# A change to a kernel

A Trainium2 kernel in raw Bass. Each change is traced through the code before it is run; then its result is given, and at the end why.

## The inputs

From the reference program:

~~~python
D_MODEL = 1024
BATCH = 1
SEQ = 512
DEPTH = 1
N_HEADS = 8
N_KV_HEADS = 2
HEAD_DIM = 64
Q_PER_KV = N_HEADS // N_KV_HEADS
ROT_DIM = HEAD_DIM // 4
ROPE_THETA = 500000.0
CMP_LEN = 32
CMP_STRIDE = 16
CMP_HIDDEN = 256
SLC_LEN = 64
SLC_TOPK = 16
WINDOW = 512
Q_BLOCK = 128
ATTN_WIDTH = N_HEADS * HEAD_DIM
KV_WIDTH = N_KV_HEADS * HEAD_DIM
SSM_WIDTH = 512
SSM_GROUP = 16
SSM_GROUPS = SSM_WIDTH // SSM_GROUP
SSM_STATE = 64
SSM_CHUNK = 128
D_FF = 2816
CONV_WIDTH = 3
EPS = 1e-6
NEG_INF = -1e30
FORCE_SCORE = 1e4
IN_SIZES = (ATTN_WIDTH, KV_WIDTH, KV_WIDTH, KV_WIDTH, KV_WIDTH, KV_WIDTH, KV_WIDTH,
            3 * N_HEADS, SSM_WIDTH, D_MODEL, D_MODEL)
IN_OFFSETS = tuple(int(v) for v in np.cumsum(IN_SIZES)[:-1])
D_IN = int(sum(IN_SIZES))
kernel_name = "hybrid_nsa_s5_convffn_block"
~~~

The reference program's inputs, by name, type and shape:

~~~text
x: float32 [1, 512, 1024]
positions: int32 [1, 512]
norm_mix: float32 [1, 1024]
w_in: float32 [1, 1024, 3864]
cmp_k_pe: float32 [1, 32, 64]
cmp_k_w1: float32 [1, 2048, 256]
cmp_k_w2: float32 [1, 256, 64]
cmp_v_pe: float32 [1, 32, 64]
cmp_v_w1: float32 [1, 2048, 256]
cmp_v_w2: float32 [1, 256, 64]
ssm_a_re: float32 [1, 32, 64]
ssm_a_im: float32 [1, 32, 64]
ssm_b_re: float32 [1, 32, 64, 16]
ssm_b_im: float32 [1, 32, 64, 16]
ssm_c_re: float32 [1, 32, 16, 64]
ssm_c_im: float32 [1, 32, 16, 64]
ssm_d: float32 [1, 512]
ssm_log_dt: float32 [1, 32]
ssm_w_glu: float32 [1, 512, 512]
w_proj_a: float32 [1, 512, 1024]
w_proj_b: float32 [1, 512, 1024]
w_out: float32 [1, 1024, 1024]
norm_ffn: float32 [1, 1024]
w_up: float32 [1, 1024, 5632]
conv_w: float32 [1, 3, 5632]
conv_b: float32 [1, 5632]
w_down: float32 [1, 2816, 1024]
norm_final: float32 [1024]
~~~

## The kernel

This version passes the check below. Parts that the changes do not touch are left out, as marked.

~~~python
from contextlib import ExitStack
import math
import numpy as np
import concourse.bass as bass
from concourse import mybir
from concourse.alu_op_type import AluOpType as ALU
ACT = mybir.ActivationFunctionType
F32 = mybir.dt.float32
F32R = mybir.dt.float32r
BF16 = mybir.dt.bfloat16
I32 = mybir.dt.int32
AX = mybir.AxisListType.X
P = 128
T = 512
D = 1024
KT = D // P
NQT = T // P
HD = 64
NKV = 2
REP = 4
NCMP = 31
NCP = 32
DFF = 2816
UPC = DFF // P
NSSM = 512
G = 32
GH = 16
NST = 64
TC = 8
NC = T // TC
NP = G // 2
HP = NP // 2
EPS = 1e-6
NEG = -1e30
RING = 4
TWO_PI = 2 * math.pi
# ... lines 37 to 39 left out
MAGIC = 1.5 * 2 ** 23
LN2H = float(np.float32(355.0 / 512.0))
LN2L = float(np.float32(math.log(2) - 355.0 / 512.0))
U_V = 0
U_KC, U_VC = 3, 4
U_U = 5
U_W1K = (9, 11, 13, 15)
U_W1V = (17, 19, 20, 22)
U_KSL, U_KWN = 10, 12
U_Q = (14, 16, 18, 21)
U_G = 23
U_GLU = 39
U_M = 41
U_O = 49
U_UP = 57
U_DN = 101
NU = 125
VN = 256 + 24
CST = {}
PRE = {}
LATE = {}
def _columns(table, names):
    at = 0
    for name, n in names:
        table[name] = (at, at + n)
        at += n
    return at
N_CST = _columns(CST, [("ident", P), ("perm", P), ("causal", P), ("cadd", NQT * 64), ("c01", NQT * 64),
                       ("freq", 1), ("eye16", GH)])
N_PRE = _columns(PRE, [("ldt", NP), ("are", NP), ("aim", NP), ("bre", NP * GH), ("bim", NP * GH),
                       ("cre", NP * GH), ("cim", NP * GH), ("w2k", 2 * HD), ("w2v", 2 * HD),
                       ("pek", 16), ("pev", 16), ("d", G)])
N_LATE = _columns(LATE, [("gmix", KT), ("gffn", KT), ("gfin", KT), ("cw", 2 * UPC * 3), ("cb", 2 * UPC)])
class Count:
    def __init__(self, eng, sem, start=0):
        self.eng, self.sem, self.n, self.reg, self.per, self.at = eng, sem, start, None, 0, 0
    def inc(self, ins):
        ins.then_inc(self.sem, 1)
        self.n += 1
        return ins
    def wait(self, back=0):
        value = self.n - back
        self.eng.wait_ge(self.sem, value if self.reg is None else self.reg * self.per + value)
    def step(self, ins):
        self.inc(ins)
        self.wait()
    def enter(self, reg, per):
        self.reg, self.per, self.at = reg, per, self.n
    def leave(self, times):
        assert self.n - self.at == self.per, (self.n - self.at, self.per)
        self.n = self.at + self.per * times
        self.reg = None
def build(nc, wst, xT, cst_d, pre_d, late_d, pos_d, outT):
    with ExitStack() as ctx:
        def at(name, shape, dt, offset):
            return nc.alloc_sbuf_tensor_at(name, shape, dt, offset=offset)
        def sem(name):
            return ctx.enter_context(nc.semaphore(name))
        K = 1024
# ... lines 99 to 108 left out
        epsc = at("epsc", [P, 1], F32, B0 + 101 * K + 512)
        R0 = B0 + 102 * K
        q32 = at("q32", [P, REP, T], F32, R0)
        ksh = at("ksh", [P, 2, NKV, T], F32R, R0 + 8 * K)
        ksl = at("ksl", [P, 2, NKV, T], F32R, R0 + 16 * K)
        vst = at("vst", [P, NQT, 2 * NKV, P], F32R, R0 + 24 * K)
        kch = at("kch", [P, NKV, NCP], F32R, R0 + 32 * K)
        kcl = at("kcl", [P, NKV, NCP], F32R, R0 + 32 * K + 256)
        vcs = at("vcs", [2 * NCP, NKV, P], F32R, R0 + 32 * K + 512)
        gt = at("gt", [P, NQT, 24], F32, R0 + 33 * K + 512)
        identb = at("identb", [P, P], BF16, R0 + 34 * K)
        maskb = at("maskb", [P, P], BF16, R0 + 34 * K + 256)
        R1 = R0 + 34 * K + 512
        pre = at("pre", [P, N_PRE], F32, R1)
        cosT = at("cosT", [P, T], F32, R1 + 6 * K)
        sinT = at("sinT", [P, T], F32, R1 + 8 * K)
        xr = at("xr", [P, 2, T], F32, R1 + 10 * K)
        rt = at("rt", [P, 2, T], F32, R1 + 14 * K)
        x2 = at("x2", [P, NKV, T], F32, R1 + 18 * K)
        fl32 = at("fl32", [P, 16, NKV, NCMP], F32, R1 + 26 * K)
        flh = at("flh", [P, 16, NKV, NCMP], F32R, R1 + 30 * K)
        fll = at("fll", [P, 16, NKV, NCMP], F32R, R1 + 34 * K)
        kcs = at("kcs", [P, NCMP], F32, R0 + 33 * K + 896)
        g32 = at("g32", [P, 2, NKV, NCMP], F32, R1 + 38 * K)
        sm = at("sm", [P, 32, NP], F32, R1 + 38 * K + 512)
        pw = at("pw", [P, 2, TC + 1, NP], F32, R1 + 40 * K + 512)
        bbar = at("bbar", [P, 2, NP, GH], F32, R1 + 24 * K)
        bb = at("bb", [P, 2, 2, NP, GH], F32, R1 + 42 * K - 256)
        ltab = at("ltab", [P, 2, HP, TC + 1, GH], F32, R1 + 46 * K - 256)
        ttab = at("ttab", [P, 2, HP, P], F32, R1 + 55 * K - 256)
        vre = at("vre", [P, 2, HP, NC], F32, R1 + 63 * K - 256)
        uin = at("uin", [P, 2 * HP, NC], F32, R1 + 67 * K + 256)
        rtab = at("rtab", [P, 2, HP, NC], F32, R1 + 18 * K)
        w2t = at("w2t", [P, 2, HP, P], F32, B0)
        ksb = at("ksb", [GH, 2 * HP, P], F32, B0)
        mtab = at("mtab", [P, 2 * HP, P], F32, B0 + 8 * K)
        atmp = at("atmp", [P, HP * (TC + 1) * GH], F32, R1 + 63 * K - 256)
        xs = at("xs", [P, 2, 2, HP, NC], F32, R1 + 55 * K - 256)
        ysb = at("ysb", [P, 2 * HP, NC], F32, R1 + 26 * K)
        uperm = at("uperm", [P, 2, TC, NC], F32, R1 + 10 * K)
        posi = at("posi", [P, T], I32, R1 + 22 * K)
        bank = [ctx.enter_context(nc.psum_tensor(f"bank{i}", [P, 512], F32)) for i in range(8)]
        u_scr = nc.dram_tensor("u_scr", (NSSM, TC, NC), F32, kind="Internal").ap()
        y_scr = nc.dram_tensor("y_scr", (NSSM, TC, NC), F32, kind="Internal").ap()
        def psum(i, *dims):
            v = bank[i][:]
            if not dims:
                return v
            n = int(np.prod(dims))
            names = "abcd"[:len(dims)]
            return v[:, 0:n].rearrange(f"p ({' '.join(names)}) -> p {' '.join(names)}",
                                       **dict(zip(names, dims)))
        def c(name, rows=slice(None)):
            return cst[rows, CST[name][0]:CST[name][1]]
        def pr(name, rows=slice(None)):
            return pre[rows, PRE[name][0]:PRE[name][1]]
        def lt(name):
            return late[:, LATE[name][0]:LATE[name][1]]
# ... lines 167 to 171 left out
        sq_ok, ss_ok = sem("sq_ok"), sem("ss_ok")
        var_ok, sd_ok = sem("var_ok"), sem("sd_ok")
        ones_ok, zero_ok = sem("ones_ok"), sem("zero_ok")
        h_ok, hh_ok, hl_ok = sem("h_ok"), sem("hh_ok"), sem("hl_ok")
        dve, act, pool = sem("dve"), sem("act"), sem("pool")
        ang_ok, trig_ok = sem("ang_ok"), sem("trig_ok")
        rope_ok = sem("rope_ok")
        bf_ok = sem("bf_ok")
        v_hi, v_lo = sem("v_hi"), sem("v_lo")
        out_ok = sem("out_ok")
        fl_ok, flh_ok, fll_ok = sem("fl_ok"), sem("flh_ok"), sem("fll_ok")
        gelu_ok = sem("gelu_ok")
        vc_ok = sem("vc_ok")
        cmp_ok, cmpe_ok = sem("cmp_ok"), sem("cmpe_ok")
        perm_ok, roped = sem("perm_ok"), sem("roped")
        kh_ok, kl_ok = sem("kh_ok"), sem("kl_ok")
        u_put = [sem(f"u_put{i}") for i in range(4)]
        u_get = sem("u_get")
        w2_ok, tr_ok, t_ok = sem("w2_ok"), sem("tr_ok"), sem("t_ok")
        l_ok, kk_ok, kse_ok, kd_ok = sem("l_ok"), sem("kk_ok"), sem("kse_ok"), sem("kd_ok")
        m_in = sem("m_in")
        vm_ok, ve_ok, xs_ok = sem("vm_ok"), sem("ve_ok"), sem("xs_ok")
        ym_ok, ye_ok, y_put, y_in = sem("ym_ok"), sem("ye_ok"), sem("y_put"), sem("y_in")
        FEAT = [U_KC, U_VC] + [U_U + i for i in range(4)]
        FEAT += [U_KSL, U_KWN] + list(U_Q)
        place = {u: n for n, u in enumerate(FEAT)}
        rope_place = {u: n for n, u in enumerate([U_KSL, U_KWN] + list(U_Q))}
        ROPE_CMP = 4
        P_AT = (0, 128, 384, 768)
        S_AT = ((2, 384), (3, 0), (2, 0), (1, 0))
        PT_AT = ((4, 0), (5, 0), (6, 0), (5, 384))
        PS_AT = (0, 512, 1024, 896)
        BANKS = ((3,), (2, 0), (1,))
        yah = at("yah", [P, REP, T], F32R, R1)
        yal = at("yal", [P, REP, T], F32R, R1 + 8 * K)
        qs = at("qs", [P, NKV, T], F32R, R1 + 16 * K)
        prob = at("prob", [P, 1280], F32, R1 + 20 * K)
# ... lines 209 to 216 left out
        pctl = at("pctl", [2 * NCP, T], F32R, B0 + 12 * K)
        nmx, sums, scale = small[:, 0:4], small[:, 4:8], small[:, 8:12]
        cmx, csum = small[:, 16:24], small[:, 24:32]
        signal = at("signal", [P, 8], F32, B0 + 101 * K + 576)
# ... lines 221 to 265 left out
        def tail_sync(sp):
            for o in range(KT):
                sp.wait_ge(fin_ok, o + 1)
                sp.dma_start(outT[:, o, :], x32[:, o]).then_inc(out_put, 16)
            sp.wait_ge(out_put, 16 * KT)
        def tail_pe(pe, ready, three):
            M = nc.tensor
# ... lines 273 to 279 left out
            with pe.Fori(0, REP, 1) as r:
                def gates_part(j, part):
                    s = (U_G + j) % RING
                    if part == 0:
                        pe.wait_ge(w_lo, r * 4 + (U_G + j + 1))
                        pe.wait_ge(g_ok, r * 4 + (j + 1))
                    for k in range(4 * part, 4 * part + 4):
                        ins = three(psum(0), wh[:, s, k], wl[:, s, k], hh[:, k], hl[:, k], k == 0, k == KT - 1)
                    if part:
                        ins.then_inc(w_used, 1)
# ... lines 290 to 325 left out
                def values_product(i):
# ... lines 327 to 336 left out
                    if b:
                        pe.wait_ge(pch_ok, r * 2 + 2)
                        pe.wait_ge(pcl_ok, r * 2 + 2)
                        M.matmul(psum(7), vcs[:, kv], pcth[:], start=False, stop=False)
                        M.matmul(psum(7), vcs[:, kv], pctl[:], start=False, stop=True).then_inc(o_ok, 1)
                gates_part(0, 0)
                scores(0)
# ... lines 344 to 400 left out
            pe.wait_ge(acc_ok, 1)
            M.matmul(psum(7), ones[:], acc[:], start=True, stop=True).then_inc(ss2_ok, 1)
            pe.wait_ge(glus_ok, 4)
            with pe.Fori(0, UPC // 2, 1) as b:
# ... lines 405 to 426 left out
            pe.wait_ge(acc_ok, 2)
            M.matmul(psum(7), ones[:], acc3[:], start=True, stop=True).then_inc(ss2_ok, 1)
        def tail_act(a, prep, c_hi):
            A = nc.scalar
# ... lines 431 to 433 left out
            def prep_next(base, j, reg, per):
                u = base + j + RING
                a.wait_ge(w_in[u % RING], reg * (16 * per // RING) + 16 * (u // RING + 1))
                a.wait_ge(w_used, reg * per + (u - RING + 1))
                A.activation(wh[:, u % RING], wf[:, u % RING], ACT.Copy).then_inc(w_hi, 1)
            with a.Fori(0, REP, 1) as r:
                def exps(i):
                    for n, tiles in enumerate(BANKS):
                        a.wait_ge(mx_ok, r * 12 + (3 * i + n + 1))
                        for t in tiles:
                            bk, at_ = S_AT[t]
                            w_ = P * (t + 1)
                            A.activation(prob[:, P_AT[t]:P_AT[t] + w_], psum(bk)[:, at_:at_ + w_], ACT.Exp,
                                         bias=nmx[:, t:t + 1], scale=1.0, accum_out=sums[:, t:t + 1]).then_inc(e_ok, 1)
                def his(i):
                    for n in range(3):
                        a.wait_ge(pt_ok, r * 12 + (3 * i + n + 1))
                        if i == 1 and n == 2:
                            for half in range(2):
                                A.activation(pcth[:, 256 * half:256 * half + 256],
                                             psum(6)[64 * half:64 * half + 64, 256:512], ACT.Copy).then_inc(pch_ok, 1)
                        w_ = 256 if n == 2 else 512
                        A.activation(pth[:, 512 * n:512 * n + w_], psum(4 + n)[:, 0:w_], ACT.Copy).then_inc(pth_ok, 1)
                def gate_raw(j):
                    prep_next(U_G, j, r, 4)
                    A.activation(graw[:, bass.ds(r * 4 + j, 1), :].rearrange("p a b -> p (a b)"), psum(0),
                                 ACT.Copy).then_inc(g_ok, 1)
                def out_lo(kv):
                    a.wait_ge(o_ok, r * 2 + (kv + 1))
                    a.wait_ge(o_free, r * 2 + (kv + 1))
                    A.activation(olo[0:HD], psum(7)[HD:P], ACT.Copy).then_inc(ol_ok, 1)
                for kv in range(NKV):
                    rows = slice(64 * kv, 64 * kv + 64)
# ... lines 467 to 488 left out
            for i in range(4):
                A.activation(yg[:, i].rearrange("p (c j) -> p j c", j=TC), yraw[:, i],
                             ACT.Gelu_apprx_tanh).then_inc(ygelu, 1)
                a.wait_ge(ygelu, i + 1)
                A.activation(ygh[:, i], yg[:, i], ACT.Copy).then_inc(ygh_ok, 1)
            def gate_sigmoids(blocks):
                for n in blocks:
                    A.activation(graw[:, n:n + KT + 1:KT, :], graw[:, n:n + KT + 1:KT, :],
                                 ACT.Sigmoid).then_inc(sg_ok, 1)
# ... lines 498 to 500 left out
            for n in range(4):
# ... lines 502 to 510 left out
                a.wait_ge(yb_ok, n + 1)
                A.activation(ybh[:, n], yb[:, n % 2], ACT.Copy).then_inc(ybh_ok, 1)
            gate_sigmoids(range(3, KT))
            with a.Fori(0, (U_UP - U_M) // RING, 1) as b:
# ... lines 515 to 518 left out
            with a.Fori(0, UPC // 2, 1) as b:
                for p_ in range(2):
# ... lines 521 to 525 left out
                    A.activation(gth[:, bass.ds(b * 2 + p_, 1), :].rearrange("p a b -> p (a b)"), sl[:],
                                 ACT.Copy).then_inc(gh_ok, 1)
            with a.Fori(0, (NU - U_DN - RING) // RING, 1) as b:
                for j in range(RING):
# ... lines 530 to 532 left out
        def tail_dve(v, own, tt, ts, stt):
            V = nc.vector
            v.wait_ge(ym_ok, 2)
            v.wait_ge(ye_ok, 4)
            def flat2(ap):
                return ap.rearrange("p a b -> p (a b)")
# ... lines 539 to 542 left out
            with v.Fori(0, REP, 1) as r:
                own.enter(r, 52)
                def maxima(i):
                    for n, tiles in enumerate(BANKS):
# ... lines 547 to 549 left out
                        for t in tiles:
                            bk, at_ = S_AT[t]
                            w_ = P * (t + 1)
                            own.inc(V.tensor_reduce(small[:, 36 + t:37 + t], psum(bk)[:, at_:at_ + w_], AX, ALU.max))
                        own.wait()
                        for m, t in enumerate(tiles):
                            ins = V.tensor_scalar(nmx[:, t:t + 1], small[:, 36 + t:37 + t], -1.0, None, ALU.mult)
# ... lines 557 to 573 left out
                def los(i):
                    for n in range(3):
                        v.wait_ge(pth_ok, r * 12 + (3 * i + n + 1))
                        cols = slice(512 * n, 512 * n + (256 if n == 2 else 512))
                        V.tensor_tensor(ptl[:, cols], psum(4 + n)[:, 0:cols.stop - cols.start],
                                        pth[:, cols].bitcast(F32), ALU.subtract).then_inc(ptl_ok, 1)
                    if i == 1:
                        v.wait_ge(pch_ok, r * 2 + 2)
                        for half in range(2):
                            cols = slice(256 * half, 256 * half + 256)
                            V.tensor_tensor(pctl[:, cols], psum(6)[64 * half:64 * half + 64, 256:512],
                                            pcth[:, cols].bitcast(F32), ALU.subtract).then_inc(pcl_ok, 1)
                def head_out(kv):
                    v.wait_ge(ol_ok, r * 2 + (kv + 1))
                    V.tensor_tensor(y32[64 * kv:64 * kv + 64], psum(7)[0:HD], olo[0:HD], ALU.add).then_inc(o_free, 1)
                def flat4(x_):
                    return x_[:].rearrange("p a b c -> p (a b c)")
# ... lines 591 to 598 left out
                own.step(V.tensor_reduce(cmx, pc8, AX, ALU.max))
                V.tensor_tensor(pc8, pc8, cmx.unsqueeze(2).to_broadcast([P, 8, NCP]), ALU.subtract).then_inc(cm_ok, 1)
                scaled(0)
                v.wait_ge(ec_ok, r + 1)
# ... lines 603 to 607 left out
                tt(c4, c4, gt[:, :, bass.ds(r * 2, 2)], ALU.mult)
                V.tensor_tensor(pc8, pc8, csum.unsqueeze(2).to_broadcast([P, 8, NCP]), ALU.mult).then_inc(pc_ok, 1)
                los(0)
                maxima(1)
# ... lines 612 to 635 left out
            with v.Fori(0, 2, 1) as b:
                own.enter(b, 12)
                for j in range(4):
# ... lines 639 to 641 left out
                    for i in range(2):
                        own.inc(V.tensor_tensor(mt[:, j % 2, i], psum(4 + 2 * (j % 2) + i),
                                                flat2(graw[:, bass.ds(b * 4 + (8 * i + j), 1), :]), ALU.mult))
                    own.wait()
                    V.tensor_tensor(mt[:, j % 2, 0], mt[:, j % 2, 0], mt[:, j % 2, 1], ALU.add).then_inc(mg_ok, 1)
                    v.wait_ge(mg_ok, b * 4 + (j + 3))
# ... lines 648 to 669 left out
            def inverse_rms(n, tmp):
                v.wait_ge(ss2_ok, n)
                V.tensor_scalar(tmp[:, 0], psum(7), 1.0 / D, EPS, ALU.mult, ALU.add).then_inc(var2_ok, 1)
                v.wait_ge(sd2_ok, n)
                own.step(V.reciprocal(rs[:], tmp[:, 1]))
                tt(tmp[:, 2], rs[:], rs[:], ALU.mult)
                tt(tmp[:, 2], tmp[:, 2], tmp[:, 0], ALU.mult)
                ts(tmp[:, 2], tmp[:, 2], -0.5, ALU.mult, 1.5, ALU.add)
                tt(rs[:], rs[:], tmp[:, 2], ALU.mult)
# ... lines 679 to 727 left out
            def load(u, s, back):
                if back is not None:
                    sp.wait_ge(w_lo, back)
                sp.dma_start(wf[:, s], wst[u]).then_inc(w_in[s], 16)
# ... lines 732 to 746 left out
            def split(s, hi, used):
                g.wait_ge(w_hi, hi)
                if used is not None:
                    g.wait_ge(w_used, used)
                nc.gpsimd.tensor_tensor(wl[:, s], wf[:, s], wh[:, s].bitcast(F32),
                                        ALU.subtract).then_inc(w_lo, 1)
# ... lines 753 to 762 left out
        def _(a):
# ... lines 764 to 769 left out
            def prep(u):
                a.wait_ge(w_in[u % RING], 16 * (u // RING + 1))
                if u >= RING:
                    a.wait_ge(w_used, u - RING + 1)
                c_hi.inc(nc.scalar.activation(wh[:, u % RING], wf[:, u % RING], ACT.Copy))
# ... lines 775 to 782 left out
            a.wait_ge(var_ok, 1)
            nc.scalar.activation(rt[:, 1], rt[:, 0], ACT.Sqrt).then_inc(sd_ok, 1)
            for k in range(KT):
                a.wait_ge(h_ok, k + 1)
                nc.scalar.activation(hh[:, k], x32[:, k], ACT.Copy).then_inc(hh_ok, 1)
            a.wait_ge(ang_ok, 1)
            for n in range(2):
                nc.scalar.activation(rt[:, n], rt[:, n], ACT.Sin).then_inc(trig_ok, 1)
            def values():
                a.wait_ge(w_used, 3)
                for t in range(NQT):
                    nc.scalar.activation(vst[:, t, :, 0:HD], psum(2 + t)[:, 0:256].rearrange("p (c d) -> p c d", d=HD),
                                         ACT.Copy)
                    nc.scalar.activation(gt[:, t, :], psum(2 + t)[:, 256:VN], ACT.Sigmoid).then_inc(v_hi, 1)
            def stack(n):
                if n:
                    a.wait_ge(fl_ok, 1)
                for kv in range(NKV):
                    src = psum(n % 2)[64 * kv:64 * kv + 64, :]
                    nc.scalar.activation(x2[0:64, kv, :], src, ACT.Copy)
                    ins = nc.scalar.activation(x2[64:128, kv, 0:T - 1], src[:, 1:T], ACT.Copy)
                c_out.inc(ins)
            def feature_done(u):
                a.wait_ge(w_used, u + 1)
            def u_block(i):
                n = place[U_U + i]
                if i >= 2:
                    a.wait_ge(u_put[i - 2], 16)
                c_out.step(nc.scalar.activation(uperm[:, i % 2], psum(n % 2)[:].rearrange("p (c j) -> p j c", j=TC),
                                                ACT.Copy))
                a.dma_start(u_scr[P * i:P * i + P], uperm[:, i % 2]).then_inc(u_put[i], 16)
            def rope_block(u):
                m = rope_place[u]
                if m < 2:
                    a.wait_ge(u_put[2 + m], 16)
                else:
                    a.wait_ge(roped, m - 1)
                c_out.inc(nc.scalar.activation(xr[:, m % 2], psum(place[u] % 2), ACT.Copy))
            def flat_hi(n):
                a.wait_ge(fl_ok, n + 1)
                if n:
                    a.wait_ge(w_used, U_W1K[3] + 1)
                nc.scalar.activation(flh[:], fl32[:], ACT.Copy).then_inc(flh_ok, 1)
            def keys(b):
                a.wait_ge(roped, b + 1)
                for kv in range(NKV):
                    for half in range(2):
                        ins = nc.scalar.activation(ksh[64 * half:64 * half + 64, b, kv, :],
                                                   rt[64 * kv:64 * kv + 64, 1, :], ACT.Copy)
                        ins.then_inc(kh_ok, 1)
            def u_load(hf):
                for i in range(2 * hf, 2 * hf + 2):
                    a.wait_ge(u_put[i], 16)
                if hf:
                    a.wait_ge(ym_ok, 1)
                for m in range(TC):
                    a.dma_start(uin[GH * m:GH * m + GH],
                                u_scr.rearrange("(g h) j c -> h j g c", h=GH)[:, TC - 1 - m, 16 * hf:16 * hf + 16, :]
                                ).then_inc(u_get, 16)
            def turned(n):
                a.wait_ge(tr_ok, n + 1)
                if n == 2:
                    a.wait_ge(ym_ok, 1)
                for i in range(2):
                    nc.scalar.activation(ttab[:, n % 2, 4 * i:4 * i + 4, :].rearrange("p a b -> p (a b)"),
                                         psum(3 + i), ACT.Copy).then_inc(t_ok, 1)
            def toeplitz(hf):
                a.wait_ge(kse_ok, hf + 1)
                if hf:
                    a.wait_ge(ym_ok, 1)
                else:
                    a.wait_ge(zero_ok, 4)
                for m in range(TC):
                    j = TC - 1 - m
                    a.dma_start(mtab[GH * m:GH * m + GH, :, GH * j:P],
                                ksb[:, :, 0:GH * (TC - j)]).then_inc(m_in, 16)
            def sums(hf):
                a.wait_ge(vm_ok, hf + 1)
                a.wait_ge(l_ok, hf + 1)
                for i in range(2):
                    nc.scalar.activation(vre[:, i].rearrange("p a b -> p (a b)"), psum(3 + i),
                                         ACT.Copy).then_inc(ve_ok, 1)
            def y_store(hf):
                a.wait_ge(ym_ok, hf + 1)
                if hf:
                    a.wait_ge(y_put, 16 * TC)
                else:
                    a.wait_ge(fll_ok, 2)
                for i in range(2):
                    ins = nc.scalar.activation(ysb[:, 8 * i:8 * i + 8, :].rearrange("p a b -> p (a b)"),
                                               psum(3 + i), ACT.Copy)
                    ins.then_inc(ye_ok, 1)
                a.wait_ge(ye_ok, 2 * hf + 2)
                for j in range(TC):
                    a.dma_start(y_scr.rearrange("(g h) j c -> h j g c", h=GH)[:, j, 16 * hf:16 * hf + 16, :],
                                ysb[GH * j:GH * j + GH]).then_inc(y_put, 16)
            def gelu(n):
                a.wait_ge(w_used, (U_W1V if n else U_W1K)[3] + 1)
                if n:
                    a.wait_ge(cmp_ok, 1)
                for i in range(2):
                    nc.scalar.activation(g32[:, i].rearrange("p a b -> p (a b)"), psum(6 + i)[:, 0:62],
                                         ACT.Gelu_apprx_tanh).then_inc(gelu_ok, 1)
            def kcmp_out():
                a.wait_ge(cmp_ok, 1)
                nc.scalar.activation(kcs[:], psum(5)[:, 0:NCMP], ACT.Copy).then_inc(cmpe_ok, 1)
            def kcmp_hi():
                a.wait_ge(roped, ROPE_CMP + 1)
                a.wait_ge(zero_ok, 3)
                for kv in range(NKV):
                    for half in range(2):
                        nc.scalar.activation(kch[64 * half:64 * half + 64, kv, 0:NCMP],
                                             rt[64 * kv:64 * kv + 64, 1, 0:NCMP], ACT.Copy).then_inc(kh_ok, 1)
            def vcmp_hi():
                a.wait_ge(cmp_ok, 2)
                a.wait_ge(zero_ok, 3)
                for kv in range(NKV):
                    nc.scalar.activation(vcs[NCP * kv:NCP * kv + NCMP, kv, 0:HD],
                                         psum(5)[NCP * kv:NCP * kv + NCMP, 0:HD], ACT.Copy).then_inc(cmpe_ok, 1)
            after = {
                2: [values],
                3: [lambda: stack(0), lambda: flat_hi(0)],
                4: [lambda: stack(1)],
                5: [lambda: u_block(0)], 6: [lambda: u_block(1)], 7: [lambda: u_block(2), lambda: u_load(0)],
                8: [lambda: u_block(3)],
                10: [lambda: rope_block(U_KSL)],
                12: [lambda: rope_block(U_KWN), lambda: turned(0), lambda: keys(0)],
                14: [lambda: rope_block(U_Q[0]), lambda: turned(1), lambda: keys(1)],
                15: [lambda: gelu(0), lambda: flat_hi(1)],
                16: [lambda: rope_block(U_Q[1])],
                17: [lambda: sums(0), kcmp_out],
                18: [lambda: rope_block(U_Q[2]), lambda: toeplitz(0)],
                20: [kcmp_hi, lambda: y_store(0), lambda: u_load(1), lambda: turned(2)],
                21: [lambda: rope_block(U_Q[3]), lambda: turned(3)],
                22: [lambda: gelu(1)],
            }
            for v in range(U_G):
                if v in after:
                    feature_done(v)
                    for f in after[v]:
                        f()
                prep(v + RING)
            sums(1)
            vcmp_hi()
            toeplitz(1)
            y_store(1)
            tail_act(a, prep, c_hi)
        @block.vector
        def _(v):
            own = Count(v, dve)
            V = nc.vector
            def tt(o, x, y, op):
                own.step(V.tensor_tensor(o, x, y, op))
            def ts(o, x, s1, op1, s2=None, op2=None):
                if op2 is None:
                    own.step(V.tensor_scalar(o, x, s1, None, op1))
                else:
                    own.step(V.tensor_scalar(o, x, s1, s2, op1, op2))
            def stt(o, x, s1, op1, y, op2):
                own.step(V.scalar_tensor_tensor(out=o, in0=x, scalar=s1, in1=y, op0=op1, op1=op2))
            names = ["dt", "ar", "th", "k", "r", "e", "t0", "t1", "s", "co", "c1", "sn", "cs", "gr", "gi", "fr", "fi",
                     "den", "rho"] + [f"u{2 ** i}{x}" for i in range(6) for x in "ri"]
            S = {n: sm[:, i, :] for i, n in enumerate(names)}
            assert len(names) <= 32
            def horner(o, x, coefs):
                ts(o, x, coefs[0], ALU.mult)
                for c_ in coefs[1:]:
                    stt(o, o, c_, ALU.add, x, ALU.mult)
            v.wait_ge(pre_in, 16)
            f = [1.0 / math.factorial(i) for i in range(12)]
            exp_c = [f[8], f[7], f[6], f[5], f[4], f[3], f[2], f[1]]
            ts(S["t0"], pr("ldt"), -150.0, ALU.max, 130.0, ALU.min)
            ts(S["k"], S["t0"], 1.0 / math.log(2), ALU.mult, MAGIC, ALU.add)
            ts(S["k"], S["k"], MAGIC, ALU.subtract)
# ... lines 957 to 983 left out
            def h_lo(k):
                v.wait_ge(hh_ok, k + 1)
                c_hl.inc(V.tensor_tensor(hl[:, k], x32[:, k], hh[:, k].bitcast(F32), ALU.subtract))
# ... lines 987 to 991 left out
            h_lo(KT - 1)
            c_hl.wait()
            v.wait_ge(pos_in, 16)
            v.wait_ge(cst_in, 16)
# ... lines 996 to 1003 left out
            tt(rt[:, 1], rt[:, 1], rt[:, 0], ALU.max)
            V.tensor_scalar(rt[:, 1], rt[:, 1], -1.0, math.pi / 2, ALU.mult, ALU.add).then_inc(ang_ok, 1)
            v.wait_ge(trig_ok, 2)
            stt(sinT[:], rt[:, 0], 2.0, ALU.mult, rt[:, 1], ALU.mult)
# ... lines 1008 to 1015 left out
            def flat(n):
                v.wait_ge(out_ok, n + 1)
                if n:
                    v.wait_ge(fll_ok, 1)
                pe = pr("pev" if n else "pek").unsqueeze(2).to_broadcast([P, 16, NCMP])
                for kv in range(NKV):
                    span = x2[:, kv, :]
                    src = bass.AP(tensor=span.tensor, offset=span.offset, ap=[list(span.ap[0]), [2, 16], [16, NCMP]])
                    (c_fl if kv else own).step(V.tensor_tensor(fl32[:, :, kv, :], src, pe, ALU.add))
            def flat_lo(n):
                v.wait_ge(flh_ok, n + 1)
                V.tensor_tensor(fll[:], fl32[:], flh[:].bitcast(F32), ALU.subtract).then_inc(fll_ok, 1)
# ... lines 1028 to 1063 left out
            def square(zr, zi, xr_, xi):
                tt(S["t0"], xr_, xr_, ALU.mult)
                tt(S["t1"], xi, xi, ALU.mult)
                stt(zi, xr_, 2.0, ALU.mult, xi, ALU.mult)
                tt(zr, S["t0"], S["t1"], ALU.subtract)
# ... lines 1069 to 1078 left out
            def power(lo, hi, by):
                n = hi - lo + 1
                xr_, xi = pw[:, 0, lo:hi + 1, :], pw[:, 1, lo:hi + 1, :]
                br, bi = (pw[:, i, by, :].unsqueeze(1).to_broadcast([P, n, NP]) for i in range(2))
                zr, zi = pw[:, 0, lo + by:hi + by + 1, :], pw[:, 1, lo + by:hi + by + 1, :]
                tt(prod[:, 0:n], xi, bi, ALU.mult)
                tt(zr, xr_, br, ALU.mult)
                tt(zr, zr, prod[:, 0:n], ALU.subtract)
                tt(prod[:, 0:n], xi, br, ALU.mult)
                tt(zi, xr_, bi, ALU.mult)
                tt(zi, zi, prod[:, 0:n], ALU.add)
# ... lines 1090 to 1102 left out
            for e in range(2):
                rows = slice(64 * e, 64 * e + 64)
                own.step(V.tensor_copy(bb[rows, :, e], bbar[rows]))
            def cplx(dst_r, dst_i, pr_, pi_, qr, qi, tmp, negate=False, last=own):
                tt(dst_r, pr_, qr, ALU.mult)
                tt(tmp, pi_, qi, ALU.mult)
                tt(dst_r, dst_r, tmp, ALU.subtract)
                tt(dst_i, pr_, qi, ALU.mult)
                tt(tmp, pi_, qr, ALU.mult)
                if negate:
                    last.step(V.scalar_tensor_tensor(out=dst_i, in0=dst_i, scalar=-1.0, in1=tmp, op0=ALU.mult,
                                                     op1=ALU.subtract))
                else:
                    last.step(V.tensor_tensor(dst_i, dst_i, tmp, ALU.add))
            def input_table(hf):
                pairs = slice(HP * hf, HP * hf + HP)
                if hf:
                    v.wait_ge(m_in, 16 * TC)
                tmp = atmp[:, 0:HP * TC * GH].rearrange("p (a b c) -> p a b c", a=HP, b=TC)
                w = [w2t[:, i].rearrange("p a (b c) -> p a b c", b=TC) for i in range(2)]
                pq = [pw[:, i, 0:TC, pairs].rearrange("p k a -> p a k").unsqueeze(3).to_broadcast([P, HP, TC, GH])
                      for i in range(2)]
                q = [bbar[:, i, pairs, :].unsqueeze(2).to_broadcast([P, HP, TC, GH]) for i in range(2)]
                cplx(w[0], w[1], pq[0], pq[1], q[0], q[1], tmp, last=c_w2)
            def output_table(hf):
                pairs = slice(HP * hf, HP * hf + HP)
                if hf:
                    v.wait_ge(ym_ok, 1)
                tmp = atmp[:, 0:HP * (TC + 1) * GH].rearrange("p (a b c) -> p a b c", a=HP, b=TC + 1)
                pq = [pw[:, i, :, pairs].rearrange("p k a -> p a k").unsqueeze(3).to_broadcast([P, HP, TC + 1, GH])
                      for i in range(2)]
                q = [pr(n).rearrange("p (a b) -> p a b", b=GH)[:, pairs, :].unsqueeze(2).to_broadcast(
                    [P, HP, TC + 1, GH]) for n in ("cre", "cim")]
                cplx(ltab[:, 0], ltab[:, 1], pq[0], pq[1], q[0], q[1], tmp, negate=True, last=c_l)
            def phases(hf):
                pairs = slice(HP * hf, HP * hf + HP)
                own.step(V.memset(rtab[:, 0, :, 0:1], 1.0))
                own.step(V.memset(rtab[:, 1, :, 0:1], 0.0))
                for i in range(6):
                    m = 2 ** i
                    u_ = [S[f"u{m}{x}"][:, pairs].unsqueeze(2).to_broadcast([P, HP, m]) for x in "ri"]
                    lo, hi = slice(0, m), slice(m, 2 * m)
                    cplx(rtab[:, 0, :, hi], rtab[:, 1, :, hi], rtab[:, 0, :, lo], rtab[:, 1, :, lo], u_[0], u_[1],
                         rt[:, 0].rearrange("p (a b) -> p a b", a=HP)[:, :, lo])
            def lags(hf):
                v.wait_ge(kk_ok, hf + 1)
                for q in range(4):
                    own.inc(V.tensor_copy(ksb[:, 4 * q:4 * q + 4, :].rearrange("p a b -> p (a b)"),
                                           psum(5)[32 * q:32 * q + GH, :]))
                own.wait()
                skip = rt[0:GH, 0, 0:256].rearrange("p (a b) -> p a b", b=GH)
                tt(skip, c("eye16", slice(0, GH)).unsqueeze(1).to_broadcast([GH, 16, GH]),
                   pr("d", slice(0, GH))[:, 16 * hf:16 * hf + 16].unsqueeze(2).to_broadcast([GH, 16, GH]), ALU.mult)
                V.tensor_tensor(ksb[:, :, 0:GH], ksb[:, :, 0:GH], skip, ALU.add).then_inc(kse_ok, 1)
                v.wait_ge(kse_ok, hf + 1)
            def states(hf):
                v.wait_ge(ve_ok, 2 * hf + 2)
                R, I = rtab[:, 0], rtab[:, 1]
                z = [xs[:, 0, 0], xs[:, 1, 0]]
                t3 = rt[:, 0].rearrange("p (a b) -> p a b", a=HP)
                tt(z[0], R, vre[:, 0], ALU.mult)
                tt(t3, I, vre[:, 1], ALU.mult)
                tt(z[0], z[0], t3, ALU.add)
                tt(z[1], R, vre[:, 1], ALU.mult)
                tt(t3, I, vre[:, 0], ALU.mult)
                tt(z[1], z[1], t3, ALU.subtract)
                ts(t3, S["rho"][:, HP * hf:HP * hf + HP].unsqueeze(2).to_broadcast([P, HP, NC]), 1.0, ALU.mult)
                own.step(V.memset(t3[:, :, 0:1], 0.0))
                for i in range(2):
                    own.step(V.tensor_tensor_scan(vre[:, i].rearrange("p a b -> p (a b)"), rt[:, 0],
                                                  z[i].rearrange("p a b -> p (a b)"), 0.0, ALU.mult, ALU.add))
                own.step(V.memset(xs[:], 0.0))
                for e in range(2):
                    rows = slice(64 * e, 64 * e + 64)
                    cplx(xs[rows, 0, e, :, 1:NC], xs[rows, 1, e, :, 1:NC], vre[rows, 0, :, 0:NC - 1],
                         vre[rows, 1, :, 0:NC - 1], R[rows, :, 0:NC - 1], I[rows, :, 0:NC - 1],
                         t3[rows, :, 0:NC - 1], last=c_xs if e else own)
            def rope(n, dst):
                v.wait_ge(perm_ok, n + 1)
                w = NCMP if n == ROPE_CMP else T
                src = kcs[:] if n == ROPE_CMP else xr[:, (n - (n > ROPE_CMP)) % 2]
                at_ = slice(31, None, 16) if n == ROPE_CMP else slice(None)
                tt(rt[:, 0, 0:w], src, cosT[:, at_], ALU.mult)
                tt(dst, psum(2)[:, 0:w], sinT[:, at_], ALU.mult)
                c_roped.step(V.tensor_tensor(dst, dst, rt[:, 0, 0:w], ALU.add))
            def keys_lo(b):
                v.wait_ge(kh_ok, 4 * b + 4)
                for kv in range(NKV):
                    rows, other = slice(64 * kv, 64 * kv + 64), slice(64 - 64 * kv, 128 - 64 * kv)
                    own.step(V.tensor_tensor(ksl[rows, b, kv, :], rt[rows, 1, :], ksh[rows, b, kv, :].bitcast(F32),
                                             ALU.subtract))
                    own.inc(V.tensor_copy(ksl[other, b, kv, :], ksl[rows, b, kv, :].bitcast(F32)))
                own.wait()
            def compressed_keys_lo():
                v.wait_ge(kh_ok, 12)
                for kv in range(NKV):
                    rows, other = slice(64 * kv, 64 * kv + 64), slice(64 - 64 * kv, 128 - 64 * kv)
                    own.step(V.tensor_tensor(kcl[rows, kv, 0:NCMP], rt[rows, 1, 0:NCMP],
                                             kch[rows, kv, 0:NCMP].bitcast(F32), ALU.subtract))
                    own.step(V.tensor_copy(kcl[other, kv, 0:NCMP], kcl[rows, kv, 0:NCMP].bitcast(F32)))
            def compressed_values_lo():
                v.wait_ge(cmpe_ok, 3)
                for kv in range(NKV):
                    rows = slice(NCP * kv, NCP * kv + NCMP)
                    V.tensor_tensor(vcs[rows, kv, HD:P], psum(5)[rows, 0:HD], vcs[rows, kv, 0:HD].bitcast(F32),
                                    ALU.subtract).then_inc(vc_ok, 1)
            input_table(0)
            rope(0, rt[:, 1])
            keys_lo(0)
            output_table(0)
            rope(1, rt[:, 1])
            keys_lo(1)
            phases(0)
            rope(2, q32[:, 0])
            lags(0)
            flat_lo(1)
            rope(3, q32[:, 1])
            states(0)
            rope(4, rt[:, 1, 0:NCMP])
            compressed_keys_lo()
            input_table(1)
            phases(1)
            rope(5, q32[:, 2])
            output_table(1)
            rope(6, q32[:, 3])
            compressed_values_lo()
            lags(1)
            states(1)
            tail_dve(v, own, tt, ts, stt)
        @block.tensor
        def _(pe):
            M = nc.tensor
            def ready(u):
                pe.wait_ge(w_lo, u + 1)
            def three(out, s_hi, s_lo, m_hi, m_lo, first, last):
                M.matmul(out, s_hi, m_hi, start=first, stop=False)
                M.matmul(out, s_hi, m_lo, start=False, stop=False)
                return M.matmul(out, s_lo, m_hi, start=False, stop=last)
            pe.wait_ge(ones_ok, 2)
            for k in range(KT):
                pe.wait_ge(sq_ok, k + 1)
                M.matmul(psum(7), ones[:], xr[:, k % 2], start=(k == 0), stop=(k == KT - 1)).then_inc(ss_ok, 1)
            for m in range(3):
                ready(U_V + m)
                for kk in range(3 if m < 2 else 2):
# ... lines 1248 to 1251 left out
                    for t in range(NQT):
                        tok = slice(P * t, P * t + P)
                        ins = three(psum(2 + t)[:, 0:VN], hh[:, k, tok], hl[:, k, tok], w_[0], w_[1],
                                    k == 0, k == KT - 1)
                ins.then_inc(w_used, 1)
            def feature(u):
                n = place[u]
                ready(u)
                if n >= 2:
                    pe.wait_ge(out_ok, n - 1)
                for k in range(KT):
                    ins = three(psum(n % 2), wh[:, u % RING, k], wl[:, u % RING, k], hh[:, k], hl[:, k],
                                k == 0, k == KT - 1)
                ins.then_inc(w_used, 1)
            def compress(u, n, m):
                ready(u)
                if m == 0:
                    pe.wait_ge(fll_ok, n + 1)
                    if n:
                        pe.wait_ge(gelu_ok, 2)
                for i in range(4):
                    for hc in range(2):
                        w_ = [b_[:, u % RING].rearrange("p a b -> p (a b)")[:, 256 * i + P * hc:256 * i + P * hc + P]
                              for b_ in (wh, wl)]
                        x_ = [b_[:, 4 * m + i].rearrange("p a b -> p (a b)") for b_ in (flh, fll)]
                        ins = three(psum(6 + hc)[:, 0:62], w_[0], w_[1], x_[0], x_[1], m == 0 and i == 0,
                                    m == 3 and i == 3)
                ins.then_inc(w_used, 1)
            def compress_out(n):
                pe.wait_ge(gelu_ok, 2 * n + 2)
                if n:
                    pe.wait_ge(cmpe_ok, 1)
                else:
                    pe.wait_ge(kse_ok, 1)
                w2 = pr("w2v" if n else "w2k").rearrange("p (a b) -> p a b", b=HD)
                for kv in range(NKV):
                    for hc in range(2):
                        if n:
                            ins = M.matmul(psum(5)[NCP * kv:NCP * kv + NCMP, 0:HD], g32[:, hc, kv, :], w2[:, hc, :],
                                           start=(hc == 0), stop=(hc == 1))
                        else:
                            ins = M.matmul(psum(5)[64 * kv:64 * kv + 64, 0:NCMP], w2[:, hc, :], g32[:, hc, kv, :],
                                           start=(hc == 0), stop=(hc == 1))
                ins.then_inc(cmp_ok, 1)
            def partner(n):
                src = kcs[:] if n == ROPE_CMP else xr[:, (n - (n > ROPE_CMP)) % 2]
                w = NCMP if n == ROPE_CMP else T
                if n == ROPE_CMP:
                    pe.wait_ge(cmpe_ok, 1)
                else:
                    pe.wait_ge(out_ok, 6 + n - (n > ROPE_CMP) + 1)
                if n:
                    pe.wait_ge(roped, n)
                else:
                    pe.wait_ge(v_lo, NQT)
                    pe.wait_ge(cst_in, 16)
                M.matmul(psum(2)[:, 0:w], c("perm"), src, start=True, stop=True).then_inc(perm_ok, 1)
            def turn(n):
                if n == 0:
                    pe.wait_ge(v_lo, NQT)
                    pe.wait_ge(cst_in, 16)
                pe.wait_ge(w2_ok, n // 2 + 1)
                if n % 2:
                    pe.wait_ge(t_ok, 2 * n)
                elif n:
                    pe.wait_ge(ye_ok, 2)
                for i in range(HP):
                    ins = M.transpose(psum(3 + i // 4)[:, P * (i % 4):P * (i % 4) + P], w2t[:, n % 2, i], c("ident"))
                ins.then_inc(tr_ok, 1)
            def lag_blocks(hf):
                pe.wait_ge(l_ok, hf + 1)
                if hf:
                    pe.wait_ge(vc_ok, 2)
                for gl in range(2 * HP):
                    q, col = gl // 4, P * (gl % 4)
                    for i in range(2):
                        ins = M.matmul(psum(5)[32 * q:32 * q + GH, col:col + P],
                                       bb[:, i, gl % 2, HP * hf + gl // 2, :],
                                       ltab[:, i, gl // 2, 0:TC, :].rearrange("p a b -> p (a b)"),
                                       start=(i == 0), stop=(i == 1))
                ins.then_inc(kk_ok, 1)
            def chunk_sums(hf):
                pe.wait_ge(t_ok, 4 * hf + 4)
                pe.wait_ge(u_get, 16 * TC * (hf + 1))
                for i in range(2):
                    for gl in range(2 * HP):
                        e, hp = gl % 2, gl // 2
                        ins = M.matmul(psum(3 + i)[64 * e:64 * e + 64, NC * hp:NC * hp + NC],
                                       ttab[:, i, hp, 64 * e:64 * e + 64], uin[:, gl, :], start=True, stop=True)
                ins.then_inc(vm_ok, 1)
            def ssm_out(hf):
                pe.wait_ge(m_in, 16 * TC * (hf + 1))
                pe.wait_ge(xs_ok, hf + 1)
                pe.wait_ge(ve_ok, 2 * hf + 2)
                for gl in range(2 * HP):
                    e, hp = gl % 2, gl // 2
                    out = psum(3 + gl // 8)[:, NC * (gl % 8):NC * (gl % 8) + NC]
                    M.matmul(out, mtab[:, gl, :], uin[:, gl, :], start=True, stop=False)
                    for i in range(2):
                        ins = M.matmul(out, ltab[:, i, hp, 1:TC + 1, :].rearrange("p a b -> p (a b)"),
                                       xs[:, i, e, hp, :], start=False, stop=(i == 1))
                ins.then_inc(ym_ok, 1)
            for u in [U_KC, U_VC] + [U_U + i for i in range(4)]:
# ... lines 1355 to 1362 left out
            partner(1)
            feature(U_Q[0])
            turn(1)
            compress(U_W1K[3], 0, 3)
            lag_blocks(0)
            feature(U_Q[1])
            partner(2)
            chunk_sums(0)
            compress(U_W1V[0], 1, 0)
            compress_out(0)
            feature(U_Q[2])
            partner(3)
            compress(U_W1V[1], 1, 1)
# ... lines 1376 to 1379 left out
            turn(2)
            feature(U_Q[3])
            turn(3)
            compress(U_W1V[3], 1, 3)
# ... lines 1384 to 1389 left out
def _blocks(w):
    return w.reshape(-1, P, w.shape[1]).transpose(1, 0, 2)
def _pack(i):
# ... lines 1393 to 1397 left out
    def put(u, a, at=0):
        a = np.asarray(a).reshape(P, -1)
        wst[u][:, at:at + a.shape[1]] = a
# ... lines 1401 to 1434 left out
    def cput(name, a):
        a = np.asarray(a, np.float32).reshape(np.shape(a)[0], -1)
        cst[:a.shape[0], CST[name][0]:CST[name][1]] = a
# ... lines 1438 to 1453 left out
    cput("freq", np.tile(row, 2)[:, None])
    cput("eye16", np.eye(GH))
    pre = np.zeros((P, N_PRE), np.float32)
    def pput(name, a):
        a = np.asarray(a).reshape(np.shape(a)[0], -1)
        pre[:a.shape[0], PRE[name][0]:PRE[name][1]] = a
    def pairs(a):
        return a.reshape(NP, 2 * NST, *a.shape[2:]).swapaxes(0, 1)
# ... lines 1462 to 1474 left out
    def lput(name, a):
        late[:, LATE[name][0]:LATE[name][1]] = np.asarray(a).reshape(P, -1)
# ... lines 1477 to 1485 left out
_DT = {"pos": I32}
_ORDER = ("wst", "xT", "cst", "pre", "late", "pos")
def _program(nc, arrays):
    args = [nc.dram_tensor(f"in_{n}", arrays[n].shape, _DT.get(n, F32), kind="ExternalInput").ap() for n in _ORDER]
    out = nc.dram_tensor("out", (P, KT, T), F32, kind="ExternalOutput").ap()
    build(nc, *args, out)
def kernel(**inputs):
    import concourse.bacc as _bacc
    from concourse.bass_utils import run_bass_kernel_spmd as _run
    arrays = _pack(inputs)
    nc = _bacc.Bacc("TRN2", target_bir_lowering=False, num_devices=1)
    _program(nc, arrays)
    r = _run(nc, [{f"in_{n}": a for n, a in arrays.items()}], core_ids=[0])
    outT = np.asarray(r.results[0]["out"])
    return np.ascontiguousarray(outT.transpose(2, 1, 0).reshape(1, T, D))
~~~

## The check

Each version is built for the chip and then run in the instruction-level simulator with its race detector on. The run must end, and the outputs must be finite and agree with the reference within bounds. A version can fail by a data race, a semaphore race, a deadlock, NaN or inf, wrong values, a read of memory that it has not written, or a refusal by the build. The simulator fills memory that was never written with NaN and refuses most reads of bytes that still belong to an earlier tile.

## Change 1, to the kernel above

~~~diff
--- before.py
+++ after.py
@@ -124,6 +124,7 @@
         sinT = at("sinT", [P, T], F32, R1 + 8 * K)
         xr = at("xr", [P, 2, T], F32, R1 + 10 * K)
         rt = at("rt", [P, 2, T], F32, R1 + 14 * K)
+        skip = at("skip", [P, G, GH], F32, R1 + 22 * K)
         x2 = at("x2", [P, NKV, T], F32, R1 + 18 * K)
         fl32 = at("fl32", [P, 16, NKV, NCMP], F32, R1 + 26 * K)
         flh = at("flh", [P, 16, NKV, NCMP], F32R, R1 + 30 * K)
@@ -187,6 +188,7 @@
         kh_ok, kl_ok = sem("kh_ok"), sem("kl_ok")
         u_put = [sem(f"u_put{i}") for i in range(4)]
         u_get = sem("u_get")
+        sk_ok = sem("sk_ok")
         w2_ok, tr_ok, t_ok = sem("w2_ok"), sem("tr_ok"), sem("t_ok")
         l_ok, kk_ok, kse_ok, kd_ok = sem("l_ok"), sem("kk_ok"), sem("kse_ok"), sem("kd_ok")
         m_in = sem("m_in")
@@ -847,7 +849,11 @@
                     nc.scalar.activation(ttab[:, n % 2, 4 * i:4 * i + 4, :].rearrange("p a b -> p (a b)"),
                                          psum(3 + i), ACT.Copy).then_inc(t_ok, 1)
             def toeplitz(hf):
-                a.wait_ge(kse_ok, hf + 1)
+                a.wait_ge(kk_ok, hf + 1)
+                for q in range(4):
+                    nc.scalar.activation(ksb[:, 4 * q:4 * q + 4, :].rearrange("p a b -> p (a b)"),
+                                         psum(5)[32 * q:32 * q + GH, :], ACT.Copy).then_inc(kse_ok, 1)
+                a.wait_ge(kse_ok, 4 * hf + 4)
                 if hf:
                     a.wait_ge(ym_ok, 1)
                 else:
@@ -1144,17 +1150,11 @@
                     lo, hi = slice(0, m), slice(m, 2 * m)
                     cplx(rtab[:, 0, :, hi], rtab[:, 1, :, hi], rtab[:, 0, :, lo], rtab[:, 1, :, lo], u_[0], u_[1],
                          rt[:, 0].rearrange("p (a b) -> p a b", a=HP)[:, :, lo])
-            def lags(hf):
-                v.wait_ge(kk_ok, hf + 1)
-                for q in range(4):
-                    own.inc(V.tensor_copy(ksb[:, 4 * q:4 * q + 4, :].rearrange("p a b -> p (a b)"),
-                                           psum(5)[32 * q:32 * q + GH, :]))
-                own.wait()
-                skip = rt[0:GH, 0, 0:256].rearrange("p (a b) -> p a b", b=GH)
-                tt(skip, c("eye16", slice(0, GH)).unsqueeze(1).to_broadcast([GH, 16, GH]),
-                   pr("d", slice(0, GH))[:, 16 * hf:16 * hf + 16].unsqueeze(2).to_broadcast([GH, 16, GH]), ALU.mult)
-                V.tensor_tensor(ksb[:, :, 0:GH], ksb[:, :, 0:GH], skip, ALU.add).then_inc(kse_ok, 1)
-                v.wait_ge(kse_ok, hf + 1)
+            def skips():
+                own.step(V.memset(skip[:], 0.0))
+                V.tensor_tensor(skip[0:GH], c("eye16", slice(0, GH)).unsqueeze(1).to_broadcast([GH, G, GH]),
+                                pr("d", slice(0, GH)).unsqueeze(2).to_broadcast([GH, G, GH]),
+                                ALU.mult).then_inc(sk_ok, 1)
             def states(hf):
                 v.wait_ge(ve_ok, 2 * hf + 2)
                 R, I = rtab[:, 0], rtab[:, 1]
@@ -1209,13 +1209,13 @@
             input_table(0)
             rope(0, rt[:, 1])
             keys_lo(0)
+            skips()
             output_table(0)
             rope(1, rt[:, 1])
             keys_lo(1)
             phases(0)
+            flat_lo(1)
             rope(2, q32[:, 0])
-            lags(0)
-            flat_lo(1)
             rope(3, q32[:, 1])
             states(0)
             rope(4, rt[:, 1, 0:NCMP])
@@ -1226,7 +1226,6 @@
             output_table(1)
             rope(6, q32[:, 3])
             compressed_values_lo()
-            lags(1)
             states(1)
             tail_dve(v, own, tt, ts, stt)
         @block.tensor
@@ -1282,7 +1281,7 @@
                 if n:
                     pe.wait_ge(cmpe_ok, 1)
                 else:
-                    pe.wait_ge(kse_ok, 1)
+                    pe.wait_ge(kse_ok, 4)
                 w2 = pr("w2v" if n else "w2k").rearrange("p (a b) -> p a b", b=HD)
                 for kv in range(NKV):
                     for hc in range(2):
@@ -1320,6 +1319,7 @@
                 ins.then_inc(tr_ok, 1)
             def lag_blocks(hf):
                 pe.wait_ge(l_ok, hf + 1)
+                pe.wait_ge(sk_ok, 1)
                 if hf:
                     pe.wait_ge(vc_ok, 2)
                 for gl in range(2 * HP):
@@ -1328,7 +1328,9 @@
                         ins = M.matmul(psum(5)[32 * q:32 * q + GH, col:col + P],
                                        bb[:, i, gl % 2, HP * hf + gl // 2, :],
                                        ltab[:, i, gl // 2, 0:TC, :].rearrange("p a b -> p (a b)"),
-                                       start=(i == 0), stop=(i == 1))
+                                       start=(i == 0), stop=False)
+                    ins = M.matmul(psum(5)[32 * q:32 * q + GH, col:col + GH], c("eye16"),
+                                   skip[:, 2 * HP * hf + gl, :], start=False, stop=True)
                 ins.then_inc(kk_ok, 1)
             def chunk_sums(hf):
                 pe.wait_ge(t_ok, 4 * hf + 4)
~~~

### Trace

1. The diff, hunk by hunk.
 - New SBUF tensor `skip` [P, 32, 16] F32 at `R1 + 22 * K`, 2048 bytes per partition.
 - New semaphore `sk_ok`.
 - `toeplitz(hf)` on ScalarE: waits `kk_ok`, does four copies `psum(5)` -> `ksb`, each incrementing `kse_ok`, then waits `kse_ok >= 4 * hf + 4`.
 - `lags` on VectorE is removed; `skips()` (memset, then a product, `sk_ok` +1) replaces it.
 - VectorE order: `skips()` before `output_table(0)`; `flat_lo(1)` moves ahead of `rope(2)`; both `lags` calls go.
 - `compress_out(0)` waits `kse_ok >= 4` instead of 1.
 - `lag_blocks` waits `sk_ok`, and adds one matmul of `c("eye16")` against `skip` per group into bank 5.

2. Space of `skip`. It covers R1+22K to R1+24K. `posi` sits on the same 2048 bytes. `x2` and `rtab` are 4096 bytes from R1+18K and end at 22K; `bbar` starts at 24K. Is `posi` still needed? Its conversion belongs to the angle work on VectorE ahead of `ang_ok`, in left-out lines; `skips()` runs far later on the same engine, after `sinT` has been computed and after `rope(0)`. `prob` covers 20K to 25K, but its first write needs `mx_ok`, and VectorE's tail starts with `v.wait_ge(ym_ok, 2)`. PE raises that in the second `ssm_out`, which needs `m_in` from `toeplitz(1)` and thus `kk_ok` 2. The overlap closes on the printed lines, apart from the unseen `posi` read.

3. Contents of `skip`. The memset goes through `own.step`, so it has completed before the product writes rows 0..15. The product gives skip[h, g, h'] = eye[h, h'] * d[h, g]. Its inputs have arrived, since VectorE waited `pre_in` and `cst_in` earlier. Rows 16..127 are zero. `c("eye16")` takes all 128 rows; rows past 15 come from the host array `cst`, whose creation is in the left-out part of `_pack`. `cput` writes only `a.shape[0]` rows, so nothing printed puts other values there.

4. The new matmul. Stationary [128, 16], moving [128, 16], output [16, 16] at partitions 32q, columns col..col+15, all F32 like the neighbouring `bb` and `ltab`. For hf=0, gl=0: q=0, col=0, skip index 0. For gl=7: q=1, col=384, index 7. For hf=1, gl=15: q=3, col=384, index 31. The removed code added `d[:, 16 * hf + gl]` to `ksb[:, gl, 0:GH]`, the same places. Does the accumulation hold? The i=0 matmul clears the written-bits of its bank and quadrant and sets those of its 128 columns; i=1 adds; the third, without start, adds on 16 of those columns. The Trainium skill's PSUM page describes exactly this rule, and says that the last flag has no effect on hardware. The next gl clears bits only, not data, and each earlier group is finished. Values are right.

5. Overlap of `ksb` with `w2t`. Both start at B0 and take 8K. ScalarE now writes `ksb` in `toeplitz(0)` after `kk_ok >= 1`. PE's order is `turn(1)`, `compress(U_W1K[3], 0, 3)`, `lag_blocks(0)`, and matmuls complete in program order by the skill's TensorE page, so both transposes have read `w2t` by then. `input_table(1)` waits `m_in >= 128`, which follows the DMAs out of `ksb`. This closes.

6. Moving `flat_lo(1)`. It waits `flh_ok >= 2`, raised by `flat_hi(1)` in `after[15]`. There ScalarE needs `w_used >= 16`, that is PE's `compress(U_W1K[3], 0, 3)`. Before that PE needs `partner(1)`, where `roped >= 1` comes from `rope(0)`. Earlier, ScalarE's `keys(1)` in `after[14]` needs `roped >= 2` from `rope(1)`, ahead of `flat_lo(1)`. No circle here.

7. `lag_blocks(0)` waits `l_ok >= 1` and `sk_ok >= 1`. Both come from VectorE, `skips()` then `output_table(0)`, with only `rope(0)` and `keys_lo(0)` ahead. `rope(0)` wants `perm_ok` 1 from `partner(0)`, whose call lies in left-out PE lines, before the printed `partner(1)`. `keys_lo(0)` wants `kh_ok` 4 from `keys(0)` in `after[12]`, reached before PE has to have passed `lag_blocks(0)`. So `kk_ok` reaches 1.

8. Who now raises `kse_ok`, and when? Formerly VectorE's `lags(0)` did, needing only `kk_ok`. Now the only increments are in `toeplitz`, called from `18: [lambda: rope_block(U_Q[2]), lambda: toeplitz(0)]` and once after the loop. Can ScalarE reach `toeplitz(0)` before PE needs the count?
 - PE: `compress(U_W1V[0], 1, 0)` is unit 17 and brings `w_used` to 18. Next comes `compress_out(0)`, with `pe.wait_ge(gelu_ok, 2)` and `pe.wait_ge(kse_ok, 4)`. Only its last matmul raises `cmp_ok` to 1. After it comes `feature(U_Q[2])`, unit 18, which would bring `w_used` to 19.
 - ScalarE at v=17: `feature_done(17)` waits `w_used >= 18`, satisfied. It runs `sums(0)`, whose `vm_ok` 1 comes from `chunk_sums(0)`, ahead of unit 17 on PE. Then `kcmp_out()` runs `a.wait_ge(cmp_ok, 1)`.
 - `cmp_ok` is 0 because PE stands at `kse_ok >= 4`, and `kse_ok` is 0 because ScalarE has not left v=17.

9. Is there a way out? The `after` table is unchanged by the diff. Even without `kcmp_out`, v=18 starts with `feature_done(18)`, needing `w_used >= 19`, which unit 18 raises only after `compress_out(0)`. Two separate circles thus close on the same PE wait. Engine instruction streams wait in program order at these semaphore waits, so no timing avoids it. VectorE cannot help, as its former `.then_inc(kse_ok, 1)` was removed. `gelu_ok` 2 comes from `gelu(0)` in `after[15]` and is not the obstacle.

10. Faults that might be met sooner. The ScalarE copies have legal start partitions (32q in, 0 out) and fp32 operands. `psum(5)` is rewritten by `compress_out(0)` only after `kse_ok` 4, so no race is added there. Nothing before the stall reads `ksb`. The second half, including `ksb` written before the `ym_ok` wait in `toeplitz(1)`, is never reached.

11. Weighing. The placement, the values of the added matmul and the moved `flat_lo(1)` hold on the printed lines. The stall is certain on every schedule: PE in `compress_out(0)` waits for `kse_ok >= 4`, while ScalarE in `kcmp_out` waits for `cmp_ok >= 1`, which that same `compress_out(0)` would raise. The forecast is a deadlock.

Verdict before the run: it deadlocks (chance of passing: 2 in 100).

### Result

The version deadlocked.

~~~text
DeadlockException: Deadlock detected!
simulate(): machine quiescent with 25 timeline(s) still parked — deadlock:
  Core 0: ACT waits for PE, PE waits for ACT.
  The program has branches, so an instruction said to be still to come may never run.
  Core 0: ACT is stuck at I-460 (Activation, kernel.py:894): cmp_ok (Sem140) is 0 and must be >= 1. PE I-3342 (Matmult, kernel.py:1292) would add 1, but comes 3 instructions after I-3339, where PE is stuck; 1 more instruction would add to it.
  Core 0: PE is stuck at I-3339 (Matmult, kernel.py:1292): kse_ok (Sem157) is 0 and must
~~~

## Trying a fix

Step 8 found this fault: ACT's wait is `cmp_ok` 0, needed 1, in `kcmp_out`; PE's is `kse_ok` 0 in `compress_out(0)`, where the cut message loses the bound, 4 in the code. ScalarE's four copies must precede `kcmp_out`; the `toeplitz(0)` DMAs can stay at 18.

~~~diff
--- before.py
+++ after.py
@@ -849,9 +849,10 @@
                     nc.scalar.activation(ttab[:, n % 2, 4 * i:4 * i + 4, :].rearrange("p a b -> p (a b)"),
                                          psum(3 + i), ACT.Copy).then_inc(t_ok, 1)
-            def toeplitz(hf):
+            def lags(hf):
                 a.wait_ge(kk_ok, hf + 1)
                 for q in range(4):
                     nc.scalar.activation(ksb[:, 4 * q:4 * q + 4, :].rearrange("p a b -> p (a b)"),
                                          psum(5)[32 * q:32 * q + GH, :], ACT.Copy).then_inc(kse_ok, 1)
+            def toeplitz(hf):
                 a.wait_ge(kse_ok, 4 * hf + 4)
                 if hf:
@@ -917,5 +918,5 @@
                 15: [lambda: gelu(0), lambda: flat_hi(1)],
                 16: [lambda: rope_block(U_Q[1])],
-                17: [lambda: sums(0), kcmp_out],
+                17: [lambda: sums(0), lambda: lags(0), kcmp_out],
                 18: [lambda: rope_block(U_Q[2]), lambda: toeplitz(0)],
                 20: [kcmp_hi, lambda: y_store(0), lambda: u_load(1), lambda: turned(2)],
@@ -931,4 +932,5 @@
             sums(1)
             vcmp_hi()
+            lags(1)
             toeplitz(1)
             y_store(1)
~~~

At v=17 `lag_blocks(0)` has already been issued ahead of the unit that raised `w_used` to 18, so `kk_ok` 1 arrives, the copies raise `kse_ok` to 4, and `compress_out(0)` can raise `cmp_ok`. The DMA waits keep their place. The second half gains no circle on printed lines: `vcmp_hi` precedes `lags(1)`. Remaining risks are the left-out users of `skip`'s bytes and the unseen PE order near the end; a pass is likely. Chance of passing: 85 in 100.

The patched version passed the check.

The run confirms that the version ends with right values and no reported race; it was not run on a chip. The patch cures the fault: four copies run ahead of `kcmp_out` and raise the count that PE still awaits. Nothing of the change is given up, and the DMAs out of `ksb` stay in entry 18. The split for the second half, `lags(1)` before `toeplitz(1)`, keeps the old order and was not tested alone.

## Why change 1 failed

Each stream meets its waits in program order; that rule comes from the code. In the kernel that passed, `lags(0)` on VectorE waited for another engine only at `kk_ok`, and neither it nor what stands ahead of it in VectorE's stream needs a step that ScalarE takes after `kcmp_out`. The Trainium skill's page on debugging hangs lists an unsatisfiable set of semaphore waits as a cause of hangs, so a chip would hang too (not run).

The trace in hindsight. The forecast of a deadlock was right, and step 8 decided it. Step 9's second circle, through `w_used >= 19`, holds in the code but was not reached in the failing run; the patched version removes it too, since the increments now come before v=18. Step 7 is wrong that only `rope(0)` and `keys_lo(0)` stand ahead of `skips()`: `input_table(0)` does too, but for `hf` 0 it waits for no other engine, so `kk_ok` still reaches 1.

Step 2 left the last read of `posi`, step 3 the zero rows of `cst`, and step 7 the place of `partner(0)` to left-out lines. The patched version keeps the placement of `skip`, the added matmul and the early `flat_lo(1)`, and it passed, so in the simulator these doubts are settled, as is the second half, which the failing run never reached.

To carry over. When an increment of a semaphore moves to another engine or to a later place in a stream, walk the stream that now holds it from its start to the new increment. Check that no wait before it depends, directly or through other engines, on the instruction that waits for this increment or on any instruction behind that one in its stream. Here that means reading the `after` table as well as `toeplitz`.
